# A change to a kernel

A Trainium2 kernel in raw Bass. Each change is traced through the code before it is run; then its result is given, and at the end why.

## The inputs

From the reference program:

~~~python
D_MODEL = 1024
BATCH = 1
SEQ = 128
DEPTH = 2
DEC_BATCH = 1
DEC_SEQ = 512
PAST_LEN = 128
GRID_W = 64
HEAD_DIM = 64
MLA_HEADS = 8
MLA_Q_LORA = 256
MLA_KV_LORA = 128
MLA_NOPE = 64
MLA_ROPE = 32
MLA_V = 64
SWA_HEADS = 4
SWA_KV_HEADS = 2
SWA_GROUP = SWA_HEADS // SWA_KV_HEADS
SWA_WINDOW = 128
SWA_BLOCK = 128
NA_HEADS = 4
NA_KH_MAX = 8
NA_KW = 16
N_GROUPS = 4
EXPERTS_PER_GROUP = 4
N_EXPERTS = N_GROUPS * EXPERTS_PER_GROUP
EXPERT_FF = 256
TOP_K = 2
N_MOD = 6
Q_BLOCK = 128
ROPE_THETA = 10000.0
EPS = 1e-6
MASK_VALUE = -1e30
MLA_SCALE = (MLA_NOPE + MLA_ROPE) ** -0.5
HEAD_SCALE = HEAD_DIM ** -0.5
MIX_WIDTH = MLA_HEADS * MLA_V + SWA_HEADS * HEAD_DIM + NA_HEADS * HEAD_DIM
IN_SWA = (SWA_HEADS + 2 * SWA_KV_HEADS) * HEAD_DIM
IN_NA = 3 * NA_HEADS * HEAD_DIM
D_IN = MLA_Q_LORA + MLA_KV_LORA + MLA_ROPE + IN_SWA + IN_NA
kernel_name = 'hybrid_dit_mla_swa_na_hmoe_step'
~~~

The reference program's inputs, by name, type and shape:

~~~text
x_prompt: float32 [1, 128, 1024]
x_sample: float32 [1, 512, 1024]
cache_mla_ckv: float32 [1, 2, 128, 128]
cache_mla_kpe: float32 [1, 2, 128, 32]
cache_swa_k: float32 [1, 2, 128, 2, 64]
cache_swa_v: float32 [1, 2, 128, 2, 64]
cache_na_k: float32 [1, 2, 128, 4, 64]
cache_na_v: float32 [1, 2, 128, 4, 64]
c: float32 [1, 1024]
c_ctx: float32 [1024]
w_mod: float32 [2, 1024, 6144]
b_mod: float32 [2, 6144]
norm1: float32 [2, 1024]
norm2: float32 [2, 1024]
w_in: float32 [2, 1024, 1696]
g_qa: float32 [2, 256]
w_uq: float32 [2, 256, 768]
g_kva: float32 [2, 128]
w_ukv: float32 [2, 128, 1024]
swa_sink: float32 [2, 4]
na_rpb: float32 [2, 4, 15, 31]
w_out: float32 [2, 1024, 1024]
w_router_grp: float32 [2, 1024, 4]
w_router_exp: float32 [2, 1024, 16]
w_gate: float32 [2, 16, 1024, 256]
w_up: float32 [2, 16, 1024, 256]
w_down: float32 [2, 16, 256, 1024]
norm_final: float32 [1024]
~~~

## The kernel

This version passes the check below. Parts that the changes do not touch are left out, as marked.

~~~python
from contextlib import ExitStack
import numpy as np
import concourse.bass as bass
from concourse import mybir
F32 = mybir.dt.float32
BF16 = mybir.dt.bfloat16
I32 = mybir.dt.int32
U32 = mybir.dt.uint32
ALU = mybir.AluOpType
ACT = mybir.ActivationFunctionType
AX = mybir.AxisListType
P = 128
D = 1024
# ... lines 14 to 19 left out
TOK = TILES * P
KEYS = KVT * P
GRID_W = 64
# ... lines 23 to 36 left out
DEEP = 4
# ... lines 38 to 63 left out
    for L in range(DEPTH):
# ... lines 65 to 73 left out
class Lane:
    def __init__(self, full, free):
        self.full, self.free = full, free
        self.number, self.freed, self.jobs, self.frees = {}, {}, 0, 0
    def take(self, pe, key, frees=1, fulls=1, after=None):
        if after is not None:
            pe.wait_ge(self.free, self.freed[after])
        elif self.frees:
            pe.wait_ge(self.free, self.frees)
        self.jobs += fulls
        self.frees += frees
        self.number[key] = self.jobs
        self.freed[key] = self.frees
    def __getitem__(self, key):
        return self.number[key]
def program(nc, t_in, t_out):
    with ExitStack() as ctx:
# ... lines 91 to 117 left out
        consts = sb("consts", [P, sum(w for _, w in CONSTS)])
# ... lines 119 to 166 left out
        BIAS = ARENA - 4 * 960
        bias, o = place(BIAS, 4, 960)
# ... lines 169 to 212 left out
        oh, _ = place(A1 + 2 * D, TOK)
# ... lines 214 to 229 left out
        r_g, r_d2, r_e2, r_m = (rtile(TILES) for _ in range(4))
        r_gd, r_ge = (rtile(TILES, 4) for _ in range(2))
        r_cmp = rtile(NE, 4)
        r_nov, r_ovb, r_gap = (rtile(NE) for _ in range(3))
        r_pr = rtile(NE, NE)
        r_ind, r_row = (rtile(NOVF, NE) for _ in range(2))
# ... lines 236 to 251 left out
        stat = {n: sb("st_" + n, [P, 8]) for n in ("mx", "m2", "nm", "sm", "es", "ri")}
        ps = ctx.enter_context(nc.psum_tensor("ps", [P, 8, 512], F32))
        def two(b, n=1024):
            return ps[:, b:b + 2, :].rearrange("p a b -> p (a b)")[:, 0:n]
        S = [Lane(sem(f"s{i}_full"), sem(f"s{i}_free")) for i in range(2)]
# ... lines 257 to 278 left out
        nmax_done, q_done = sem("nmax_done"), sem("q_done")
# ... lines 280 to 292 left out
        ov = [{n: sem(f"ov{L}_{n}") for n in ("x", "w", "xT", "xTe", "h", "sg", "hid", "hT", "hTe", "d", "y", "out", "zero", "full", "soon", "same")}
# ... lines 294 to 300 left out
        def out_bank(i, half):
            return (S[0], 0) if (i, half) == (LAST, 1) else (M, 7)
        def turn_bank(i, half):
            return (S[1], 2) if (i, half) == (LAST, 0) else (M, 7)
# ... lines 305 to 324 left out
        def pair_list(phase):
            out = []
            if phase == 2:
                for c in range(2):
                    for t in range(4):
                        lo, hi = max(t - 1, 0), min(t + 1, 3)
                        m0 = {0: 1, 1: 0, 2: 0, 3: 4}[t] * P
                        n = hi - lo + 2
                        out.append(dict(kind="swa", heads=(c, c + 2), t=t, c=c, chunk=4 + c, n=n,
                                        k=[(0, lo * P, (hi + 1) * P), ((n - 1) * P, 4 * P, 5 * P)],
                                        mask=[cst["swa"][:, m0:m0 + n * P]] * 2, v=[*range(lo, hi + 1), 4]))
                for c in range(2):
                    for t in range(4):
                        j0 = (7 - 2 * t) * 64
                        out.append(dict(kind="na", heads=(2 * c, 2 * c + 1), t=t, c=c, chunk=6 + c, n=5,
                                        k=[(0, 0, 512), (512, 512, 640)],
                                        mask=[bias[:, 2 * c + h, j0:j0 + 512] for h in range(2)], v=[*range(5)]))
                for c in range(2):
                    out.append(dict(kind="swa", heads=(c, c + 2), t=4, c=c, chunk=4 + c, n=1, k=[(0, 640, 768)],
                                    mask=[cst["swa"][:, P:2 * P]] * 2, v=[5]))
                for c in range(2):
                    out.append(dict(kind="ctx", heads=(2 * c, 2 * c + 1), t=4, c=c, chunk=6 + c, n=1, k=[(0, 640, 768)],
                                    mask=[cst["swa"][:, P:2 * P]] * 2, v=[5]))
            else:
                for t in ORDER:
                    for c in range(4):
                        keys = [(0, 640, 768)] if t == 4 else [(0, 0, 512), (512, 512, 640)]
                        out.append(dict(kind="mla", heads=(2 * c, 2 * c + 1), t=t, c=c, chunk=c, n=1 if t == 4 else 5,
                                        k=keys, v=[5] if t == 4 else [*range(5)]))
            return out
        PAIRS = {2: pair_list(2), 4: pair_list(4)}
        SINKS = sum(2 * (pr["kind"] == "swa") for pr in PAIRS[2])
        PBASE = {2: 0, 4: 2 * len(PAIRS[2])}
        PPL = 2 * (len(PAIRS[2]) + len(PAIRS[4]))
        STEPS = {2: len(PAIRS[2]) + 4, 4: PROJ[-1] + POS[LAST] + 2}
        pb = {2: pb2, 4: pb4}
        pt = {2: pt2, 4: pt4}
        def queries(pr, h):
            if pr["kind"] == "mla":
                return qT[0:QK, pr["heads"][h], pr["t"] * P:(pr["t"] + 1) * P]
            q = qs if pr["kind"] == "swa" else qn
            return q[64 * h:64 * h + 64, pr["c"], pr["t"] * P:(pr["t"] + 1) * P]
        def keys(pr, h, lo, hi):
            if pr["kind"] == "mla":
                return kT[0:QK, pr["heads"][h], lo:hi]
            if pr["kind"] == "swa":
                return ksT[64 * h:64 * h + 64, lo:hi]
            return knT[64 * h:64 * h + 64, pr["c"], lo:hi]
        def value_rows(pr, h, j):
            if pr["kind"] == "mla":
                return v_mla[:, j, pr["heads"][h] * 64:pr["heads"][h] * 64 + 64]
            at = 64 * h if pr["kind"] == "swa" else 128 + 64 * pr["heads"][h]
            return v_loc[:, j, at:at + 64]
        def column(p, h):
            return slice(2 * (p % 4) + h, 2 * (p % 4) + h + 1)
        def split(phase, n):
            return (n, 0) if n == 1 or phase == 2 else (3, n - 3)
        SHORT = min(p for p, pr in enumerate(PAIRS[2]) if pr["n"] == 1)
        WIDE = min(p for p, pr in enumerate(PAIRS[2]) if pr["kind"] == "na")
# ... lines 384 to 389 stand in the diff
            return two(2, w) if phase == 2 and p >= APART and h else two(4, w)
        block = ctx.enter_context(nc.Block())
        @block.tensor
        def _(pe):
            def transpose(out, in_):
                return pe.transpose(out, in_, ident)
            def spin(b, n):
                for _ in range(n):
                    pe.matmul(ps[:, b, 0:256], zeros[:, 0:P], zeros[:, :], start=True, stop=True)
            def mod_group(L, g, ks=range(KD)):
                first = (L, g) == (0, 0)
                if ks[0] == 0:
                    M.take(pe, ("mod", L, g))
                if first:
                    pe.wait_ge(mod0_in[ks[0] // 2], 64)
                else:
                    pe.wait_ge(mod_in[ks[0] // 4], 64 * mod_no(L, g))
                for k in ks:
                    for i in range(4):
                        mm = pe.matmul(ps[32 * i:32 * i + 32, 7, :], sc[:, k, :], (slot0 if first else slot)[i][:, k, :],
                                       start=(k == 0), stop=(k == KD - 1), tile_position=(0, 32 * i))
                if ks[-1] == KD - 1:
                    mm.then_inc(M.full, 1)
                elif not first:
                    mm.then_inc(mod_half, 1)
            def mod_columns(L):
                M.take(pe, ("mc", L))
                pe.wait_ge(mods_done, 3 * L + 1)
                for c in range(4):
                    mm = transpose(ps[:, 7, c * P:(c + 1) * P], mrow[:, 0, c * P:(c + 1) * P])
                mm.then_inc(M.full, 1)
            def mod_columns2(L, g):
                M.take(pe, ("mc2", L, g))
                pe.wait_ge(mods_done, 3 * L + g + 1)
                for c in range(4):
                    mm = transpose(ps[:, 7, c * P:(c + 1) * P], mrow[:, g, c * P:(c + 1) * P])
                mm.then_inc(M.full, 1)
            def shift_logits(L):
                M.take(pe, ("bw", L))
                pe.wait_ge(mc2_done, 2 * (L + 1))
                for k in range(KD):
                    for kind in range(2):
                        mm = pe.matmul(ps[64 * kind:64 * kind + 64, 7, 0:RW], modc2[:, kind, 0, k:k + 1].broadcast_to([P, 64]),
                                       wr[:, k, :], start=(k == 0), stop=(k == KD - 1))
                mm.then_inc(M.full, 1)
            def attention(L, phase):
                pairs = PAIRS[phase]
                base = PPL * L + PBASE[phase]
                def scores(p, halves):
                    pr = pairs[p]
                    parts = pr["k"][::-1] if pr["kind"] == "na" else pr["k"]
                    for h in halves:
                        if phase == 4:
                            S[h].take(pe, ("s", L, phase, p))
                            continue
                        S[h].take(pe, ("s", L, phase, p), frees=0, fulls=2 if pr["kind"] == "na" else 1)
                        if p:
                            pe.wait_ge(nmax_done, base + 2 * (p - 1) + h + 1)
                    for n, (at, lo, hi) in enumerate(parts):
                        for h in halves:
                            mm = pe.matmul(two(score_bank(phase, p, h))[:, at:at + hi - lo], queries(pr, h), keys(pr, h, lo, hi),
# ... lines 451 to 456 stand in the diff
                    after = None
                    if phase == 2 and (0 < p < WIDE or p > APART):
                        after = ("p", L, phase, p - 1, h)
                    if phase == 2 and (p, h) in ((0, 1), (APART, 1)):
                        after = ("p", L, phase, p - 1, 1) if p else ("xp", L, TILES - 1)
                    T.take(pe, ("p", L, phase, p, h), frees=2 if d else 1, after=after)
                    pe.wait_ge(pn_done, base + 2 * p + h + 1)
                    for j in range(n):
                        o = turned(phase, p, h, n * P)[:, j * P:(j + 1) * P] if j < a else ps[:, 5, (j - a) * P:(j - a + 1) * P]
                        mm = transpose(o, pb[phase][:, p % DEEP, h, j * P:(j + 1) * P])
                    mm.then_inc(T.full, 1)
                def values(p):
                    pr = pairs[p]
                    O.take(pe, ("o", L, phase, p))
                    pe.wait_ge(T.free, T.freed[("p", L, phase, p, 1)])
                    for j in range(pr["n"]):
                        for h in range(2):
                            mm = pe.matmul(ps[64 * h:64 * h + 64, 6, 0:P], value_rows(pr, h, pr["v"][j]),
                                           pt[phase][p % 2][h][:, j * P:(j + 1) * P],
                                           start=(j == 0), stop=(j == pr["n"] - 1))
                    mm.then_inc(O.full, 1)
                for s in range(STEPS[phase]):
                    turning = 3 <= s < len(pairs) + 3
                    if phase == 4:
                        ranks(L, s - 1)
                    if phase == 2:
                        together = turning and (s - 3 < WIDE or s - 3 > APART)
                        if turning:
                            turn(s - 3, 0)
                        if together:
                            turn(s - 3, 1)
                        if s == 3:
                            spin(7, 3)
                        if s < len(pairs):
                            scores(s, (0, 1))
                        if s < 2:
                            spin(7, 4)
                        if turning and not together:
                            turn(s - 3, 1)
                        if s == len(pairs) + 1:
                            pe.wait_ge(nmax_done, base + 2 * len(pairs))
# ... lines 498 to 510 stand in the diff
                        for g, at in enumerate(MOD_AT):
                            if s in (at, at + 1) and (g < 2 or L < DEPTH - 1):
                                ks = range(4 * (s - at), 4 * (s - at) + 4)
                                mod_group(L + g // 2, (g + 1) % 3, ks)
                        for g in (1, 2):
                            if s == MOD_AT[g - 1] + 3:
                                mod_columns2(L, g)
                        if s == MOD_AT[2] + 3 and L < DEPTH - 1:
                            mod_columns(L + 1)
                    if phase == 4:
                        if s == SHIFT_AT:
                            shift_logits(L)
                        beside(L, s)
            def rank(L, i):
                O.take(pe, ("pos", L, i))
                pe.wait_ge(pick_done, TILES * L + i + 1)
                pe.matmul(ps[:, 6, 0:NE], upper, r_T, start=True, stop=False, skip_group_check=True)
                pe.matmul(ps[:, 6, 0:NE], ones, r_sum[:, i - 1, :] if i else cst["first"],
                          start=False, stop=True, skip_group_check=True).then_inc(O.full, 1)
            def ranks(L, s):
                for i in range(TILES):
                    if s - PROJ[i] == ROUTE[i] and i < LAST:
                        O.take(pe, ("rt", L, i))
                        pe.wait_ge(M.free, M.freed[("h2", L, i, 1)])
                        for k in range(KD):
                            mm = pe.matmul(ps[:, 6, 0:RW], h2T[:, k * P:(k + 1) * P], wr[:, k, :],
                                           start=(k == 0), stop=(k == KD - 1))
                        mm.then_inc(O.full, 1)
                    if s - PROJ[i] == POS[i]:
                        rank(L, i)
                        if i == LAST:
                            first_rows(L, 3, 1)
                            first_rows(L, LAST, 0)
                            first_rows(L, LAST, 1)
                            M.take(pe, ("total", L))
                            pe.wait_ge(sum_done, TILES * (L + 1))
                            for n, j in ((0, i), (1, 0)):
                                mm = pe.matmul(ps[:, 7, n * NE:(n + 1) * NE], ones, r_sum[:, j, :], start=(n == 0), stop=True,
                                               skip_group_check=True)
                            mm.then_inc(M.full, 1)
            def first_rows(L, i, half):
                if i == 0:
                    pe.wait_ge(S[half].free, S[half].freed[("s", L, 4, len(PAIRS[4]) - 1)])
                pe.wait_ge(oh_done, TILES * L + i + 1)
                pe.wait_ge(h_done, h2_no(L, i))
                for k in range(4):
                    at = (4 * half + k) * P
                    mm = pe.matmul(ps[:, 1 + 2 * half, k * P:(k + 1) * P], h2_rows(i)[:, at:at + P],
                                   oh[:, i * P:(i + 1) * P], start=(i == 0 and k == 0), stop=(i == LAST),
                                   skip_group_check=True)
                if i == LAST:
                    mm.then_inc((half_xT, e_xT)[half], 1)
            def beside(L, s):
                for i in range(TILES):
                    t, n = ORDER[i], s - PROJ[i]
                    if n == ROUTE[i] - 1 and i == LAST:
                        T.take(pe, ("rt", L, i))
                        pe.wait_ge(S[1].free, S[1].freed[("h2", L, i, 0)])
# ... lines 569 to 571 left out
                    for half in range(2):
# ... lines 573 to 575 left out
                        lane.take(pe, ("h2", L, i, half))
# ... lines 577 to 581 left out
                    if n in (OUT, OUT + 1):
                        half = n - OUT
                        lane, b = out_bank(i, half)
                        lane.take(pe, ("out", L, i, half))
# ... lines 586 to 609 left out
            def turn_entry(L, i):
                T.take(pe, ("h", L, i), frees=2)
# ... lines 612 to 616 left out
            for quarter in range(4):
# ... lines 618 to 621 left out
                if quarter < 3:
                    spin(3, 6)
            mod_columns(0)
            spin(3, 5)
            for L in range(DEPTH):
                def turn_context():
                    T.take(pe, ("xp", L, 5), frees=2)
# ... lines 629 to 632 left out
                    O.take(pe, ("xn", L, 5))
                    transpose(ps[:, 6, 0:P], ck[:, 288:416])
                    transpose(ps[:, 6, P:2 * P], ck[:, 416:544]).then_inc(O.full, 1)
                def turn_proj(i):
                    q = proj[:, i % 2, :]
                    T.take(pe, ("xp", L, i), frees=2)
# ... lines 639 to 645 left out
                    O.take(pe, ("xn", L, i))
                    pe.wait_ge(S[1].free, S[1].freed[("in", L, i)])
# ... lines 648 to 650 left out
                if L > 0:
                    spin(7, 1)
                    turn_entry(L, 0)
                    spin(7, 3)
                for s in range(TILES + 1):
                    if s < TILES:
                        pe.wait_ge(T.free, T.freed[("h", L, s)])
                        for half in range(2):
                            S[half].take(pe, ("in", L, s))
# ... lines 660 to 667 left out
                            mm.then_inc(S[half].full, 1)
# ... lines 669 to 674 left out
                spin(7, 3)
                meet(pe, "pe")
                attention(L, 2)
                spin(3, 2)
                meet(pe, "pe")
                pe.wait_ge(small_in, 48 * (L + 1))
                def uq(i):
                    t = ORDER[i]
                    T.take(pe, ("uq", L, i))
# ... lines 684 to 688 left out
                def qturn(i):
                    S[i % 2].take(pe, ("qt", L, i))
# ... lines 691 to 694 left out
                    mm.then_inc(S[i % 2].full, 1)
                for i in range(TILES + 1):
                    if i < TILES:
                        uq(i)
                    if i < 4:
                        S[i % 2].take(pe, ("uk", L, i))
# ... lines 701 to 703 left out
                        mm.then_inc(S[i % 2].full, 1)
                    lane, b = ((O, 6), (M, 7))[i % 2]
                    lane.take(pe, ("uv", L, i))
# ... lines 707 to 711 left out
                spin(7, 3)
# ... lines 713 to 771 left out
                def late_turn(r):
                    some = LATE_LIST[L][4 * r:4 * r + 4]
                    M.take(pe, ("late", L, r))
# ... lines 775 to 848 left out
        def _(sp):
# ... lines 850 to 884 left out
            for L in range(DEPTH):
                w_out = t_in["w_out"][L].rearrange("(k p) n -> p k n", p=P)
                sp.wait_ge(post_done, TILES * L + 1)
                sp.wait_ge(S[1].free, S[1].freed[("in", L, 0)])
# ... lines 889 to 893 left out
                sp.dma_start(bias, t_in["rpb"][L]).then_inc(rpb_in, 16)
                for half in range(2):
                    sp.wait_ge(S[half].full, S[half][("in", L, TILES - 1)])
# ... lines 897 to 936 left out
                for i in range(TILES):
                    t = ORDER[i]
                    for half in range(2):
# ... lines 940 to 948 left out
                        if (i, half) == (LAST, 0):
                            for h in range(2):
                                sp.wait_ge(S[h].full, S[h][("s", L, 4, len(PAIRS[4]) - 1)])
                            for kind in (1, 0):
                                row_load(rowG2[:, kind, :], 5, kind, g2_in)
                    if i == LAST:
# ... lines 955 to 957 left out
                        sp.wait_ge(S[0].full, S[0][("out", L, i, 1)])
# ... lines 959 to 984 left out
                            sp.dma_start(w_gu[q][:, n], t_in[w][L][bass.ds(e, 1)].rearrange(
                                "o (p k) n -> (o p) k n", k=KD)).then_inc(ew_in[q], 16)
                        sp.dma_start(w_dn[q], t_in["w_down"][L][bass.ds(e, 1)].rearrange(
                            "o (p k) n -> (o p) k n", k=2)).then_inc(ew_in[q], 16)
                sp.wait_ge(xs_out, 16 * TILES * (L + 1))
                for i in range(2 if L < DEPTH - 1 else TILES):
                    x_load(xbuf, i)
                if L < DEPTH - 1:
                    sp.wait_ge(e_d, E0 + 13)
                    in_load(L + 1, 0)
                sp.wait_ge(scat_out, 160 * (L + 1))
                sp.wait_ge(e_y, E0 + NE)
                sp.dma_start(slots[15 * ROOM:15 * ROOM + P, :], yb[:, 1, :]).then_inc(yl_out, 16)
                if L < DEPTH - 1:
                    for i in range(2):
                        sp.wait_ge(y_in[i], 32 * (L + 1))
                    for c in range(1, 4):
                        in_load(L + 1, c)
                    for i in range(2, TILES):
                        x_load(xbuf, i)
                    small_loads(L + 1)
                sp.wait_ge(ctl_done, L + 1)
                n_ov = sp.value_load(ctl[0:1, 0:1], min_val=0, max_val=NOVF)
                with sp.If(n_ov > 0):
                    sp.wait_ge(e_d, E0 + NE)
                    for c in range(NOVF):
                        e = sp.value_load(ctl[0:1, 1 + c:2 + c], min_val=0, max_val=NE - 1)
                        row = sp.value_load(ctl[0:1, 1 + NOVF + c:2 + NOVF + c], min_val=0, max_val=SLOTS - P)
                        if c:
                            sp.wait_ge(ov[L]["out"], 16 * c)
                        sp.dma_start(xg[:, 0, :], slots[bass.ds(row, P), :]).then_inc(ov[L]["x"], 16)
                        for n, w in enumerate(("w_gate", "w_up")):
                            sp.dma_start(w_gu[3][:, n], t_in[w][L][bass.ds(e, 1)].rearrange(
                                "o (p k) n -> (o p) k n", k=KD)).then_inc(ov[L]["w"], 16)
                        sp.dma_start(w_dn[3], t_in["w_down"][L][bass.ds(e, 1)].rearrange(
                            "o (p k) n -> (o p) k n", k=2)).then_inc(ov[L]["w"], 16)
                if L == DEPTH - 1:
                    for i in range(TILES):
                        t = ORDER[i]
                        sp.wait_ge(fin_done, i + 1)
                        dst = t_out["y_prompt"] if t == 4 else t_out["y_sample"][t * P:(t + 1) * P, :]
                        sp.dma_start(dst, x7[:, i, :]).then_inc(x7_out[i], 16)
                    for i in range(TILES):
                        sp.wait_ge(x7_out[i], 16 * DEPTH)
        @block.scalar
        def _(act):
            def attention(L, phase):
                pairs = PAIRS[phase]
                base = PPL * L + PBASE[phase]
                def exps(p, h):
                    pr, w, col = pairs[p], pairs[p]["n"] * P, column(p, h)
                    buf = pb[phase][:, p % DEEP, h, :]
                    act.wait_ge(nmax_done, base + 2 * p + h + 1)
                    if pr["kind"] == "swa":
                        act.wait_ge(sink_set, SINKS * L + sum(2 * (r["kind"] == "swa") for r in pairs[:p]) + h + 1)
                    if phase == 4 and p >= DEEP:
                        act.wait_ge(T.full, T[("p", L, phase, p - DEEP, h)])
                    if phase == 2:
# ... lines 1043 to 1048 stand in the diff
                def copy(p, h):
                    n = pairs[p]["n"]
                    a, d = split(phase, n)
                    act.wait_ge(T.full, T[("p", L, phase, p, h)])
                    if p >= 2:
                        act.wait_ge(O.full, O[("o", L, phase, p - 2)])
                    act.activation(pt[phase][p % 2][h][:, 0:a * P], turned(phase, p, h, a * P), ACT.Copy).then_inc(T.free, 1)
                def outputs(p):
                    pr = pairs[p]
                    act.wait_ge(O.full, O[("o", L, phase, p)])
                    act.activation(hoT[:, AT[pr["t"]], pr["chunk"], :], ps[:, 6, 0:P], ACT.Copy).then_inc(O.free, 1)
                for s in range(STEPS[phase]):
                    turning = 3 <= s < len(pairs) + 3
                    if phase == 2:
                        for h in range(2):
                            if turning:
                                copy(s - 3, h)
                        for h in range(2):
                            if s < len(pairs):
                                exps(s, h)
                    else:
                        for h in range(2):
                            if turning:
                                copy(s - 3, h)
                            if s < len(pairs):
                                exps(s, h)
                    if 4 <= s < len(pairs) + 4:
                        outputs(s - 4)
                    if phase == 4:
                        beside(L, s)
            def beside(L, s):
                for i in range(TILES):
                    n = s - PROJ[i]
                    if n in (OUT + 2, OUT + 3):
                        half = n - OUT - 2
                        at = 18 * half + i
                        act.wait_ge(res_done, 2 * (TILES * L + i) + half + 1)
                        then(act, "act", act.activation(junk4.bitcast(BF16)[:, 0:512],
                                                        heads[:, i, half * 512:(half + 1) * 512], ACT.Square, scale=D ** -0.5,
                                                        accum_out=ssq[:, at:at + 1]))
                        if half:
                            act.sem_inc(sq_done, 1)
                    if n == TURN0[i]:
                        kind = int(ORDER[i] == 4)
                        lane, b = turn_bank(i, 0)
                        act.wait_ge(lane.full, lane[("h2", L, i, 0)])
                        act.wait_ge(mc2_done, 2 * (L + 1))
                        if i:
                            act.wait_ge(O.full, O[("rt", L, i - 1)])
                        for k in range(4):
                            cp = act.activation(h2T[:, k * P:(k + 1) * P], ps[:, b, k * P:(k + 1) * P], ACT.Copy,
                                                scale=modc2[:, kind, 1, k:k + 1])
# ... lines 1101 to 1108 left out
            def square(L, i):
# ... lines 1110 to 1115 left out
                act.activation(j7, x7[:, i, :], ACT.Square, scale=D ** -0.5, accum_out=ssq[:, i:i + 1]).then_inc(sq_done, 1)
# ... lines 1117 to 1121 left out
            def h_evict(L, i):
# ... lines 1123 to 1129 left out
                for k in range(4):
                    cp = act.activation(hT[:, i, k, :], ps[:, 4, k * P:(k + 1) * P], ACT.Identity,
                                        bias=modc[:, kind, 0, k:k + 1], scale=modc[:, kind, 1, k:k + 1])
                cp.then_inc(T.free, 1)
            junk = junk1.bitcast(BF16)
            for L in range(DEPTH):
# ... lines 1136 to 1138 left out
                for s in range(TILES + 1):
# ... lines 1140 to 1142 left out
                    if s < TILES:
# ... lines 1144 to 1147 left out
                        act.wait_ge(S[0].free, S[0].freed[("in", L, i)])
                        if i:
                            act.wait_ge(sq2_done, TILES * L + i)
                        act.activation(junk[:, 0:256], proj[:, i % 2, 0:256], ACT.Square, scale=256 ** -0.5,
                                       accum_out=ssq[:, 8 + 2 * i:9 + 2 * i])
                        act.activation(junk[:, 256:384], proj[:, i % 2, C_CKV:C_CKV + 128], ACT.Square, scale=128 ** -0.5,
                                       accum_out=ssq[:, 9 + 2 * i:10 + 2 * i]).then_inc(sq2_done, 1)
                        if s + 2 < TILES:
                            prepare(L, s + 2)
                        act.wait_ge(S[1].full, S[1][("in", L, i)])
# ... lines 1158 to 1162 left out
                        act.activation(v_loc[:, kv, :], ps[:, 3, 0:384], ACT.Copy).then_inc(S[1].free, 1)
                    if s >= 1:
                        for i in ([5, 0] if s == 1 else [s - 1]):
# ... lines 1166 to 1177 left out
                            if i < 5:
                                act.activation(qn[:, :, t0:t0 + P], ps[:, 6, 0:256].rearrange("p (k n) -> p k n", k=2),
                                               ACT.Copy, scale=HEAD_SCALE)
# ... lines 1181 to 1187 left out
                for i in range(TILES + 1):
                    if i < TILES:
                        act.wait_ge(T.full, T[("uq", L, i)])
                        if i >= 2:
                            act.wait_ge(S[i % 2].full, S[i % 2][("qt", L, i - 2)])
                        act.activation(qt[:, i % 2, :], two(4, 768), ACT.Copy, scale=MLA_SCALE).then_inc(T.free, 1)
                    if i in (1, 3):
                        act.wait_ge(S[1].full, S[1][("uk", L, i)])
                        act.activation(kT[0:64, 2 * i, :], two(2, 768)[0:64], ACT.Copy)
                        act.activation(kT[0:64, 2 * i + 1, :], two(2, 768)[64:128], ACT.Copy).then_inc(S[1].free, 1)
# ... lines 1198 to 1200 left out
                    if i >= 1 and (i - 1) % 2 == 0:
                        t0 = ORDER[i - 1] * P
                        act.wait_ge(S[0].full, S[0][("qt", L, i - 1)])
                        act.activation(qT[0:QK, :, t0:t0 + P], two(0)[0:QK].rearrange("p (h n) -> p h n", h=8),
                                       ACT.Copy).then_inc(S[0].free, 1)
# ... lines 1206 to 1208 left out
                act.activation(r_ge, r_gd, ACT.Exp).then_inc(rx1_done, 1)
                act.wait_ge(rx2, L + 1)
                act.activation(r_e2, r_d2, ACT.Exp).then_inc(rx2_done, 1)
# ... lines 1212 to 1244 left out
                if L == DEPTH - 1:
                    for i in range(TILES):
# ... lines 1247 to 1254 left out
                        act.activation(j7, src, ACT.Square, scale=D ** -0.5,
                                       accum_out=ssq[:, 24 + i:25 + i]).then_inc(fin_sq, 1)
        @block.gpsimd
        def _(pool):
            def rstd(col, w=1):
                r = rsd[:, col:col + w]
                then(pool, "pool", pool.tensor_scalar(r, ssq[:, col:col + w], EPS, None, ALU.add))
# ... lines 1262 to 1302 left out
            for L in range(DEPTH):
# ... lines 1304 to 1331 left out
                for p, pr in enumerate(PAIRS[2]):
# ... lines 1333 to 1339 left out
                    if 2 <= p < 6:
                        if p == 2:
                            pool.wait_ge(rpb_in, 16 * (L + 1))
                        bh = bias[:, p - 2, :].rearrange("p (j c) -> p j c", j=15)
# ... lines 1344 to 1430 left out
        def _(dve):
# ... lines 1432 to 1495 left out
            def late_one_hot(L, n):
                i, e = LATE_LIST[L][n]
                t = ORDER[i]
                go(TS(late_oh(n), gqa[:, 0:P], late_q[:, e, t, 0:1], late_w[:, t, 0:1], ALU.is_equal, ALU.mult))
                go(TS(late_two, gqa[:, 0:P], late_q[:, e, t, 1:2], late_w[:, t, 1:2], ALU.is_equal, ALU.mult))
                go(TT(late_oh(n), late_oh(n), late_two, ALU.add))
                dve.sem_inc(late_done, 1)
            def late_copy(L, r):
                dve.wait_ge(M.full, M[("late", L, r)])
                dve.tensor_copy(late_round(L, r), ps[:, 7, :]).then_inc(M.free, 1)
            def add_x(L, i, b):
                dve.wait_ge(x7_in[i], 16 * (L + 2))
                STT(x7[:, i, :], b, wts[:, ORDER[i], 0:1], x7[:, i, :], ALU.mult, ALU.add).then_inc(comb_done, 1)
            def combine(L, i, a, b):
                blend(L, i, a, b)
                add_x(L, i, b)
            def h_scale(L, i):
                dve.wait_ge(rs_done, norm_no(L, 1, i))
                if i >= 2:
                    dve.wait_ge(T.full, T[("h", L, i - 2)])
                TS(y1[:, i % 2, :], x7[:, i, :], rsd[:, i:i + 1], None, ALU.mult).then_inc(hA_done, 1)
            def h_evict(L, i):
                dve.wait_ge(T.full, T[("h", L, i)])
                dve.wait_ge(mc_done, L + 1)
                if i and L > 0:
                    dve.wait_ge(x7_out[i - 1], 16 * L)
                kind = int(ORDER[i] == 4)
                for k in range(4, KD):
                    cp = TS(hT[:, i, k, :], ps[:, 5, (k - 4) * P:(k - 3) * P], modc[:, kind, 1, k:k + 1],
                            modc[:, kind, 0, k:k + 1], ALU.mult, ALU.add)
                cp.then_inc(T.free, 1)
            def rope(x, cos, sin, tmp, heads, dim):
                h4 = dim // 4
                def v(a):
                    return a.rearrange("p (h d) -> p h d", h=heads)
                def halves(a, j):
                    return a.rearrange("p (m s d) -> p m s d", s=2, d=h4)[:, :, j, :]
                def table(a, j):
                    return a.rearrange("p (m s d) -> p m s d", s=2, d=h4)[:, :, j, :].unsqueeze(1).broadcast_to([P, heads, 2, h4])
                n = heads * dim
                TT(v(tmp[:, 0, 0:n]), v(x), cos.unsqueeze(1).broadcast_to([P, heads, dim]), ALU.mult)
                for j in range(2):
                    o = halves(tmp[:, 1, 0:n], j).rearrange("p (h a) d -> p h a d", a=2)
                    i = halves(x, 1 - j).rearrange("p (h a) d -> p h a d", a=2)
                    last = TT(o, i, table(sin, j), ALU.mult)
                then(dve, "dve", last)
                return TT(x, tmp[:, 0, 0:n], tmp[:, 1, 0:n], ALU.add)
            def attention(L, phase):
                pairs = PAIRS[phase]
# ... lines 1545 to 1550 stand in the diff
                    pr, w, kept = pairs[p], pairs[p]["n"] * P, [0, 0]
                    for h in range(2):
                        if p >= DEEP:
                            dve.wait_ge(T.full, T[("p", L, phase, p - DEEP, h)])
                        if pr["kind"] == "na":
                            dve.wait_ge(S[h].full, S[h][("s", L, phase, p)] - 1)
                            steps["dve"] += 1
                            kept[h] = steps["dve"]
                            TS(pb[phase][:, p % DEEP, h, 512:640], two(2 * h)[:, 512:640], -1.0, -NEG, ALU.mult, ALU.min,
                               accum_out=stat["m2"][:, column(p, h)]).then_inc(step["dve"], 1)
                    if pr["kind"] == "na":
                        w = 512
                    for h in range(2):
                        least = -NEG
                        dve.wait_ge(S[h].full, S[h][("s", L, phase, p)])
                        if pr["kind"] == "swa":
                            least = sink[:, pr["heads"][h]:pr["heads"][h] + 1]
                        if pr["kind"] == "na":
                            dve.wait_ge(bias_done, 4 * L + pr["heads"][h] + 1)
                            dve.wait_ge(step["dve"], kept[h])
                            least = stat["m2"][:, column(p, h)]
                        dve.tensor_tensor_reduce(pb[phase][:, p % DEEP, h, 0:w], two(score_bank(phase, p, h), w), pr["mask"][h], -1.0, least,
                                                 ALU.add, ALU.min, stat["nm"][:, column(p, h)]).then_inc(nmax_done, 1)
                def copy(p, h):
                    a, d = split(phase, pairs[p]["n"])
                    if d:
                        dve.wait_ge(T.full, T[("p", L, phase, p, h)])
                        if p >= 2:
                            dve.wait_ge(O.full, O[("o", L, phase, p - 2)])
                        dve.tensor_copy(pt[phase][p % 2][h][:, a * P:(a + d) * P], ps[:, 5, 0:d * P]).then_inc(T.free, 1)
                def normalise(p):
                    w = pairs[p]["n"] * P
# ... lines 1583 to 1589 stand in the diff
                    for h in range(2):
                        buf = pb[phase][:, p % DEEP, h, 0:w]
                        TS(buf, buf, stat["ri"][:, column(p, h)], None, ALU.mult).then_inc(pn_done, 1)
                for s in range(STEPS[phase] + 1):
                    turning = 3 <= s < len(pairs) + 3
                    if phase == 4 and s == SHIFT_AT + 1:
                        shift_logits(L)
                    if phase == 4 and s >= 1:
                        ranked(L, s - 1)
                    if phase == 2 and s < len(pairs):
                        masked(s)
                    for h in range(2):
                        if s < len(pairs) and phase == 4:
                            maximum(s, h)
                        if turning and phase == 4:
                            copy(s - 3, h)
                    if phase == 4 and s >= 1:
                        projected(L, s - 1)
                    if 1 <= s <= len(pairs):
                        normalise(s - 1)
                    if phase == 4 and s >= 1:
                        beside(L, s - 1)
                    if phase == 2:
                        for g, at in enumerate(MOD_AT):
                            if s == at + 2 and (g < 2 or L < DEPTH - 1):
                                mod_rows(L + g // 2, (g + 1) % 3)
                        for g in (1, 2):
                            if s == MOD_AT[g - 1] + 4:
                                mod_columns2(L, g)
                        if s == MOD_AT[2] + 4 and L < DEPTH - 1:
                            mod_columns(L + 1)
            def projected(L, s):
                for i in range(TILES):
                    t, n = ORDER[i], s - PROJ[i]
                    if n in (OUT, OUT + 1):
                        half = n - OUT
                        cols = slice(half * 512, (half + 1) * 512)
                        lane, b = out_bank(i, half)
                        dve.wait_ge(lane.full, lane[("out", L, i, half)])
                        if (i, half) == (0, 0):
                            dve.wait_ge(g1_in, 32 * (L + 1))
                        then(dve, "dve", TT(heads[:, i, cols], ps[:, b, :], rowG1[:, int(t == 4), cols], ALU.mult))
                        dve.sem_inc(lane.free, 1)
                    if n == TURN1[i]:
                        dve.wait_ge(M.full, M[("h2", L, i, 1)])
                        TT(h2T[:, 512:1024].rearrange("p (k n) -> p k n", k=4), ps[:, 7, :].rearrange("p (k n) -> p k n", k=4),
                           modc2[:, int(t == 4), 1, 4:8].unsqueeze(2).broadcast_to([P, 4, P]), ALU.mult).then_inc(M.free, 1)
            def logits(L, i):
# ... lines 1638 to 1659 left out
            def pick(L, i):
# ... lines 1661 to 1673 left out
                elif L:
# ... lines 1675 to 1739 left out
            for L in range(DEPTH):
# ... lines 1741 to 1758 left out
                for s in range(TILES + 1):
                    if s < TILES:
                        i = s
                        q = proj[:, i % 2, :]
                        dve.wait_ge(S[0].full, S[0][("in", L, i)])
# ... lines 1764 to 1768 left out
                        dve.tensor_copy(q[:, 416:800], ps[:, 1, 0:384]).then_inc(S[0].free, 1)
                        dve.wait_ge(S[0].free, S[0].freed[("in", L, i)])
# ... lines 1771 to 1801 left out
                for i in range(TILES + 1):
                    if i in (0, 2):
                        dve.wait_ge(S[0].full, S[0][("uk", L, i)])
                        dve.tensor_copy(kT[0:64, 2 * i, :], two(0, 768)[0:64])
                        dve.tensor_copy(kT[0:64, 2 * i + 1, :], two(0, 768)[64:128]).then_inc(S[0].free, 1)
# ... lines 1807 to 1827 left out
                    if i >= 1 and (i - 1) % 2 == 1:
                        t0 = ORDER[i - 1] * P
                        dve.wait_ge(S[1].full, S[1][("qt", L, i - 1)])
                        dve.tensor_copy(qT[0:QK, :, t0:t0 + P], two(2)[0:QK].rearrange("p (h n) -> p h n", h=8)).then_inc(S[1].free, 1)
# ... lines 1832 to 1870 left out
                go(dve.tensor_reduce(r_nov, r_cmp, AX.X, ALU.add))
# ... lines 1872 to 1874 left out
                dve.tensor_reduce(r_ctl[:, 0:1], r_nov, AX.X, ALU.add)
                go(dve.tensor_reduce(r_ovb, r_pr, AX.X, ALU.add))
# ... lines 1877 to 1879 left out
                dve.tensor_reduce(r_ctl[:, 1:1 + NOVF], r_ind, AX.X, ALU.add)
                go(TT(r_row, r_ind, r_gap.unsqueeze(1).broadcast_to([P, NOVF, NE]), ALU.mult))
                go(dve.tensor_reduce(r_ctl[:, 1 + NOVF:1 + 2 * NOVF], r_row, AX.X, ALU.add))
# ... lines 1883 to 1889 left out
                go(dve.tensor_reduce(r_g, r_ge, AX.X, ALU.add))
# ... lines 1891 to 1945 left out
                    dve.tensor_copy(soon_w, late_w).then_inc(ov[L]["full"], 1)
# ... lines 1947 to 1977 left out
def constants(norm1, norm2):
    p = np.arange(P)
    col = p % GRID_W
    start = np.clip(col - 8, 0, GRID_W - 16)
# ... lines 1982 to 1985 left out
    before = np.where(key >= query, 0, far)
    after = np.where(key <= query, 0, far)
# ... lines 1988 to 2060 left out
~~~

## The check

Each version is built for the chip and then run in the instruction-level simulator with its race detector on. The run must end, and the outputs must be finite and agree with the reference within bounds. A version can fail by a data race, a semaphore race, a deadlock, NaN or inf, wrong values, a read of memory that it has not written, or a refusal by the build. The simulator fills memory that was never written with NaN and refuses most reads of bytes that still belong to an earlier tile.

## Change 1, to the kernel above

~~~diff
--- before.py
+++ after.py
@@ -384,6 +384,9 @@
         APART = SHORT - 3
         def score_bank(phase, p, h):
             return h if phase == 2 and p >= SHORT else 2 * h
+        CTX = 4
+        def early_scores(p, h):
+            return ps[:, p, h * P:(h + 1) * P]
         def turned(phase, p, h, w):
             if phase == 2 and p < WIDE:
                 return ps[:, 4 + h, 0:w]
@@ -451,6 +454,15 @@
                                            start=(at % 512 == 0), stop=True, skip_group_check=True)
                             if n == len(parts) - 1 or pr["kind"] == "na":
                                 mm.then_inc(S[h].full, 1)
+                def all_context_scores():
+                    for p in range(CTX):
+                        pr = pairs[p]
+                        S[p // 2].take(pe, ("s", L, phase, p), frees=2)
+                        for h in range(2):
+                            (_, lo, hi), = pr["k"]
+                            mm = pe.matmul(early_scores(p, h), queries(pr, h), keys(pr, h, lo, hi),
+                                           start=(h == 0), stop=True, skip_group_check=True)
+                        mm.then_inc(S[p // 2].full, 1)
                 def turn(p, h):
                     n = pairs[p]["n"]
                     a, d = split(phase, n)
@@ -498,13 +510,16 @@
                         if s > len(pairs):
                             spin(3, 1)
                     else:
+                        if s == 0:
+                            all_context_scores()
+                            spin(7, 3)
                         for h in range(2):
-                            if s < len(pairs):
+                            if CTX <= s < len(pairs):
                                 scores(s, (h,))
-                                if s < 4:
-                                    spin(7, 2)
                             if turning:
                                 turn(s - 3, h)
+                            if (s, h) == (CTX, 0):
+                                spin(7, 2)
                     if 4 <= s < len(pairs) + 4:
                         values(s - 4)
                     if phase == 2:
@@ -1043,6 +1058,9 @@
                         w += int(pr["kind"] == "swa")
                         act.activation(buf[:, 0:w], buf[:, 0:w], ACT.Exp, bias=stat["nm"][:, col], scale=-1.0,
                                        accum_out=stat["sm"][:, col]).then_inc(ex_done, 1)
+                    elif p < CTX:
+                        act.activation(buf[:, 0:w], early_scores(p, h), ACT.Exp, bias=stat["nm"][:, col], scale=1.0,
+                                       accum_out=stat["sm"][:, col]).then_inc(S[p // 2].free, 1)
                     else:
                         act.activation(buf[:, 0:w], two(2 * h, w), ACT.Exp, bias=stat["nm"][:, col], scale=1.0,
                                        accum_out=stat["sm"][:, col]).then_inc(S[h].free, 1)
@@ -1545,6 +1563,10 @@
                 base = PPL * L + PBASE[phase]
                 def maximum(p, h):
                     w, nm = pairs[p]["n"] * P, stat["nm"][:, column(p, h)]
+                    if p < CTX:
+                        dve.wait_ge(S[p // 2].full, S[p // 2][("s", L, phase, p)])
+                        dve.tensor_reduce(nm, early_scores(p, h), AX.X, ALU.max, negate=True).then_inc(nmax_done, 1)
+                        return
                     dve.wait_ge(S[h].full, S[h][("s", L, phase, p)])
                     dve.tensor_reduce(nm, two(2 * h, w), AX.X, ALU.max, negate=True).then_inc(nmax_done, 1)
                 def masked(p):
@@ -1583,7 +1605,7 @@
                     if phase == 2:
                         dve.wait_ge(ex_done, len(pairs) * 2 * L + 2 * p + 2)
                     else:
-                        for h in range(2):
+                        for h in (range(p // 2, p // 2 + 1) if p < CTX else range(2)):
                             dve.wait_ge(S[h].free, S[h].freed[("s", L, phase, p)])
                     two_cols = slice(2 * (p % 4), 2 * (p % 4) + 2)
                     then(dve, "dve", dve.reciprocal(stat["ri"][:, two_cols], stat["sm"][:, two_cols]))
~~~

### Trace

1. The diff, hunk by hunk.
 - Helpers: `CTX = 4` and `early_scores(p, h)`, which is PSUM bank p, columns h*128 to h*128+127.
 - PE: `all_context_scores` takes `S[p // 2]` with `frees=2`, writes both heads of pair p into bank p, and increments full once.
 - PE loop: the four pairs are issued at s == 0, followed by `spin(7, 3)`. Per-pair `scores` starts at s = 4. The `spin(7, 2)` calls of s < 4 go, and one comes at (4, 0).
 - ACT `exps`, p < 4: reads `early_scores`, increments `S[p // 2].free`.
 - DVE `maximum`, p < 4: waits on `S[p // 2].full`, reduces `early_scores`.
 - DVE `normalise`, p < 4: waits on one lane only.

2. Are pairs 0 to 3 the one-block pairs? `pair_list(4)` walks `for t in ORDER`, four c values each, and only t == 4 gives a single key part. `(_, lo, hi), = pr["k"]` fails to unpack unless ORDER begins with 4. The value of ORDER is left out. If ORDER starts with 4, then lo, hi = 640, 768 and every output is [128, 128], matching w = 128. All four pairs then fit the helper.

3. Bank ownership on entry. Lane S[0] guards banks 0 and 1, since its users write `two(0)`; S[1] guards banks 2 and 3. Pairs 0 and 1 map to banks 0 and 1 under S[0], pairs 2 and 3 to banks 2 and 3 under S[1]. The first take of each lane waits for all of its former frees, the `qt` evictions included. No old reader remains.

4. Accumulation flags. For p = 0, h = 0 has start=True and clears the bits of bank 0 over the written quadrants. Then h = 1 has start=False on columns 128 to 255, whose bits are clear, so it overwrites. The Trainium skill's PSUM page describes this as a working idiom for disjoint columns. Both operands use partitions 0 to QK-1, so the two matmuls are in one row position. Values are right.

5. Does the lane count hang? Let S[0].frees be F. Pair 0 waits for F and raises it to F+2. Pair 1 therefore waits for free >= F+2, meaning both exps of pair 0, while PE is still in s = 0. ACT at s = 0 has only `exps(0,0)` and `exps(0,1)`; they need `nmax_done`, which DVE supplies at s = 0 from pair 0's full. That passes. Pair 2 waits for G on S[1]; pair 3 waits for G+2, the exps of pair 2. ACT reaches those at s = 2, and `copy(0, h)` first appears at s = 3. DVE at s = 1 does `maximum(1)` and `normalise(0)`; at s = 2 it does `maximum(2)`. None waits for a PE turn. Pair 3 is issued, and PE reaches `turn(0)` at s = 3. The batching is mostly serialised but moves.

6. Could DVE `shift_logits` at `SHIFT_AT + 1` block `maximum(2)`? That needs SHIFT_AT of 0 or 1, which is left out. In the old code spins into bank 7 ran through s = 3 without a lane wait, so a SHIFT_AT below 3 would have let them overwrite shift results still unread. A value of 3 or more is implied, and no hang follows. If it were exactly 3, the new `spin(7, 2)` at s = 4 would hit bank 7 before a guaranteed DVE read. The printed lines cannot settle that one.

7. `normalise` waits. For p = 1, `range(0, 1)` waits on S[0].freed = F+4, which covers both halves of `exps(1)`. For p = 3, `range(1, 2)` waits on G+4. Both `sm` columns are complete before `reciprocal`.

8. Statistics reuse, `column(p, h)` repeating every 4. `maximum(6, 0)` overwrites the nm column that `exps(2, 0)` read. That exp now increments S[1], while pair 6 head 0 runs on S[0]. DVE has earlier executed `normalise(2)`, waiting for G+2 on S[1], so the order holds. For `maximum(4, h)`, `normalise(0)` came at s = 1. For p = 4, the S[0] take waits for F+4 and the S[1] take for G+4, covering all four banks before they are rewritten.

9. Who touches one bank at one time? Run pair 0. DVE executes `maximum(0, 0)` on bank 0, columns 0 to 127, and raises `nmax_done` to base+1. Its next instruction is `maximum(0, 1)`: the wait is `S[0].full` at the same number, already met, so it reads bank 0, columns 128 to 255. `copy` is not active at s = 0, so nothing stands between them. ACT meanwhile waits in `exps(0, 0)` for base + 0 + 0 + 1, the value just reached, and then reads `early_scores(0, 0)`, bank 0, columns 0 to 127. Thus a DVE read and an ACT read of bank 0, all 128 partitions, are released by the same completion.

10. Is anything ordering those two? ACT would have to wait for base+2 before the first exp, or DVE for S[0].free before the second maximum. Neither line exists. Before the change, head 0 read `two(0)` and head 1 `two(2)`, in different banks, so the same overlap was harmless. The skill's PSUM page says two engines in one bank and quadrant collide even when both only read and even with disjoint columns, and that readers then get wrong data. The pattern repeats in banks 1, 2 and 3 for pairs 1 to 3.

11. PE against the readers: pair 1 goes to bank 1 while bank 0 is read, pair 2 to bank 2 while bank 1 is read. The banks differ. The spins use bank 7, which PE used for spins in the same region before, apart from s = 4 noted in step 6. PE adds no certain conflict.

12. Weighing. Counts, flags, statistics and the hang question hold on the printed lines. What remains is the unordered pair `maximum(p, 1)` on DVE and `exps(p, 0)` on ACT in bank p. It is met at the first pair of phase 4 in layer 0. The bank 7 spin is only possible and comes later. The forecast is a PSUM bank conflict reported as a data race; the residual doubt is whether the detector treats two reads as a conflict.

Verdict before the run: it fails with a data race (chance of passing: 23 in 100).

### Result

The version failed with a data race.

~~~text
PsumBankConflict: PSUM bank conflict (core 0): Activation READ(ps) and the earlier DVE READ(ps) both use PSUM bank 0, partitions 0-31, and nothing orders them: the earlier instruction is DVE instruction #303 and engine Activation is only synchronized with DVE instructions through #302.
Prior Instruction I-9109 : DVE TensorReduce wait:S[s0_full]>=39 out=[dt.float32@st_nm_set+1:[[8, 128], [1, 1]]] in=[dt.float32@ps_set+128:[[4096, 128], [1, 128]]] op=AluOpType.max axis=AxisListType.X negate=True  update:S[nmax_done]++1
Current Instruction I-6362 : ACT Activation wait:S[nmax_done]>=41 out=[dt.float32@ring_set:[[16384, 128], [1, 128]], dt.float32@st_sm_set:[[8, 128], [1, 1]]] in=[dt.float32@ps_set:[[4096, 128], [1, 128]], dt.float32@st_nm_set:[[8, 128], [1, 1]], 1, 0] func=ActivationFunctionType.Exp  update:S[s0_free]++1
~~~

## Trying a fix

Steps 9 and 10 found it: DVE #303 is `maximum(0, 1)`, reading `ps_set+128` after `s0_full` >= 39, and the Activation is `exps(0, 0)`, released at `nmax_done` >= 41. It needs 42, both maxima; the same wait serves all four context pairs.

~~~diff
--- before.py
+++ after.py
@@ -1050,5 +1050,6 @@
                     pr, w, col = pairs[p], pairs[p]["n"] * P, column(p, h)
                     buf = pb[phase][:, p % DEEP, h, :]
-                    act.wait_ge(nmax_done, base + 2 * p + h + 1)
+                    last = 1 if phase == 4 and p < CTX else h
+                    act.wait_ge(nmax_done, base + 2 * p + last + 1)
                     if pr["kind"] == "swa":
                         act.wait_ge(sink_set, SINKS * L + sum(2 * (r["kind"] == "swa") for r in pairs[:p]) + h + 1)
~~~

For pairs 0 to 3 both exps now follow both maxima, so ACT enters bank p after DVE has left it. DVE cannot be held between them: up to s = 3 its `copy` has d = 0 and waits for nothing, and the pair's full covers both heads. No count changes. The remaining risk is the spin into bank 7 at s = 4, should it meet an unread shift result; SHIFT_AT is not printed. Chance of passing: 84 in 100.

The patched version passed the check.

The run confirms that waiting for `base + 2 * p + 2` on ACT closes the conflict; the patched version was not run on a chip. The patch cures the fault and keeps the batched scores. It gives up the overlap of head 0's exp with head 1's maximum in pairs 0 to 3. By the printed lines, a DVE wait for head 0's exp before the second maximum would also do; it was not run.

## Why change 1 failed

The deciding rule is in the Trainium skill's PSUM page and in the message: two engines may not be in one bank and quadrant at once, reads and disjoint columns included.

Before the change, `two(2 * h, w)` kept head 0 in bank 0 and head 1 in bank 2, so this overlap was harmless.

A chip would be harmed too: the PSUM page measured `PSUM_COLLISION` and wrong data for ScalarE and VectorE reads that overlap.

The trace in hindsight. The forecast was right; steps 9 and 10 decided it. The message settles step 12's doubt: two reads count as a conflict.

Step 11 is false in "pair 1 goes to bank 1 while bank 0 is read": pair 1's take waits for F+2, after both exps of pair 0. Pair 2, by contrast, can be written while bank 1 is read.

Step 3 is false in "since its users write `two(0)`; S[1] guards banks 2 and 3": `score_bank` returns `h` from SHORT on, so head 1 under S[1] starts at bank 1.

Steps 2 and 6 rested on the left-out ORDER and SHIFT_AT. The patched version keeps the `spin(7, 2)` that step 6 doubted; its pass shows no fault there in the simulator.

To carry over. When PSUM tiles of two heads are packed into one bank and the same quadrants, check for each reader whether the increment after head 0's read releases another engine into that bank while head 1's read is still to come; disjoint columns and read-only access do not excuse it.
